# A change to a kernel

A Trainium2 kernel in Tile. Each change is traced through the code before it is run; then its result is given, and at the end why.

## The inputs

From the reference program:

~~~python
D_MODEL = 1024
BATCH = 1
SEQ = 256
DEPTH = 2
N_MEM = 256
D_MIX = D_MODEL
CONV_HEADS = 4
CONV_DIM = D_MIX // 4
CONV_WIDTH = 3
REC_HEADS = 4
REC_DIM = D_MIX // 2
REC_HEAD_DIM = REC_DIM // REC_HEADS
REC_EXPAND = 128
REC_FDIM = REC_HEADS * REC_EXPAND
CHUNK = 64
POOL_DIM = D_MIX - CONV_DIM - REC_DIM
POOL_WINDOWS = (2, 4, 8, 16)
POOL_GROUP = POOL_DIM // len(POOL_WINDOWS)
D_IN = 3 * CONV_DIM + 2 * REC_FDIM + 2 * REC_DIM + POOL_DIM
CA_HEADS = 4
CA_HEAD_DIM = D_MODEL // CA_HEADS
D_FF = 2816
ALPHA = (2.0 * DEPTH) ** 0.25
BETA = (8.0 * DEPTH) ** -0.25
LN_EPS = 1e-5
RMS_EPS = 1e-6
HEAD_DIM = 64
ROPE_THETA = 10000.0
EPS = 1e-6
Q_BLOCK = 128
A_HEADS = 4
MOBA_BLOCK = 256
MOBA_TOPK = 3
B_HEADS = 8
B_KV_HEADS = 2
WINDOW = 128
C_HEADS = 4
C_HALF = HEAD_DIM // 2
N_BRANCH = 3
CONV_W = 3
A_W = A_HEADS * HEAD_DIM
B_QW = B_HEADS * HEAD_DIM
B_KVW = B_KV_HEADS * HEAD_DIM
C_W = C_HEADS * HEAD_DIM
IN_COLS = sum(IN_SIZES)
_drawn_inputs = setup_inputs
def setup_inputs(seed=0):
    out = dict(first_inputs(seed))
    for name, value in second_inputs(seed + 1).items():
        if name != "x":
            out[name + "_2"] = value
    return out
def setup_inputs(seed=0):
    import zlib
    import numpy as np
    out = dict(_drawn_inputs(seed))
    spreads = {}
    factors = {'rec_norm_g': 8.0,
     'pool_scale': 8.0,
     'attn_norm_2': 2.759,
     'qn_a_2': 8.0,
     'kn_a_2': 8.0,
     'qn_b_2': 8.0,
     'kn_b_2': 8.0,
     'sinks_2': 5.985,
     'qn_c_2': 6.21,
     'kn_c_2': 5.924,
     'lam_k1_2': 6.246,
     'subln_2': 4.83,
     'mlp_norm_2': 3.692,
     'conv_b_2': 6.39}
    for name, (base, spread) in spreads.items():
        noise = np.random.default_rng([zlib.crc32(name.encode()), seed]).standard_normal(out[name].shape)
        drawn = base * np.exp(spread * noise) if base else spread * noise
        out[name] = __import__('jax').numpy.asarray(drawn.astype(out[name].dtype))
    for name, factor in factors.items():
        out[name] = (out[name] * factor).astype(out[name].dtype)
    return out
~~~

## The kernel

This version passes the check below. Parts that the changes do not touch are left out, as marked.

~~~python
from contextlib import ExitStack
import numpy as np
import concourse.bass as bass
import concourse.tile as tile
from concourse import mybir
from concourse.masks import make_identity
F32 = mybir.dt.float32
F32R = mybir.dt.float32r
U8 = mybir.dt.uint8
AF = mybir.ActivationFunctionType
OP = mybir.AluOpType
AX = mybir.AxisListType
PSUM = bass.MemoryType.PSUM
D = 1024
DEPTH = 2
DFF = 2816
NC_FF = DFF // 256
ALPHA = (2.0 * DEPTH) ** 0.25
POOL_WINDOWS = (2, 4, 8, 16)
FFN_DEPTH, MLP_DEPTH = 3, 4
LEVELS = (1, 2, 4, 8, 16)
NEG = -1.0e30
LAM_INIT = [0.8 - 0.6 * float(np.exp(-0.3 * i)) for i in range(DEPTH)]
MIX_ORDER = (0, 1, 6, 7, 2, 3, 4, 5)
def _slabs(w, kts=None):
    k, n = w.shape
    kts = list(range(k // 128)) if kts is None else list(kts)
    t = w.reshape(k // 128, 128, n // 512, 512)[kts]
    t = t.reshape(len(kts) // 2, 2, 128, n // 512, 512).transpose(3, 0, 2, 1, 4)
    return t.reshape(-1, 128, 1024)
def _slabs256(w):
    return w.reshape(2, 4, 128, 256).transpose(0, 2, 1, 3).reshape(2, 128, 1024)
def _ffn_order(depth):
    order = [("G", c) for c in range(depth)]
    for c in range(NC_FF):
        order.append(("D", c))
        if c + depth < NC_FF:
            order.append(("G", c + depth))
    return order
def _ffn_slabs(gate, up, down, depth):
    k = gate.shape[0]
    both = np.concatenate([gate.reshape(k, NC_FF, 1, 256), up.reshape(k, NC_FF, 1, 256)], axis=2)
    g = _slabs(both.reshape(k, NC_FF * 512)).reshape(NC_FF, 4, 128, 1024)
    d = down.reshape(NC_FF, 2, 128, 1024)
    return np.concatenate([(g if kind == "G" else d)[c] for kind, c in _ffn_order(depth)], axis=0)
def _qb_perm():
    cols = []
    for j in range(4):
        for h in (j, 4 + j):
            cols.extend(range(64 * h, 64 * h + 64))
    return np.array(cols)
# ... lines 52 to 86 left out
    def cols(v):
        return np.swapaxes(v.reshape(DEPTH, -1, 128), 1, 2)
# ... lines 89 to 101 left out
    def sw(v):
        h = v.shape[1] // 2
        return np.concatenate([v[:, h:], v[:, :h]], axis=1)
# ... lines 105 to 129 left out
    def rope(dim):
        inv = 1.0 / (f(10000.0) ** (np.arange(0, dim, 2, dtype=f) / f(dim)))
        ang = np.arange(256, dtype=f)[:, None] * inv.astype(f)[None, :]
        c, s = np.cos(ang).astype(f), np.sin(ang).astype(f)
        return np.concatenate([c, c], axis=1), np.concatenate([-s, s], axis=1)
# ... lines 135 to 140 left out
class Chain:
    def __init__(self, kern, gen):
        self.k, self.gen, self.ready, self.done = kern, gen, kern.t, False
    def step(self):
        k = self.k
# ... lines 146 to 148 left out
        except StopIteration:
            d, self.done = None, True
        if d is None or self.done:
            self.ready = max(k.mark, k.t)
        elif isinstance(d, At):
            self.ready = max(d, k.t)
        elif isinstance(d, float):
            self.ready = k.t + d
        else:
            self.ready = max(k.t, k.when[d.tensor.name])
        k.mark = outer
class Seg:
    def __init__(self, units, deps=None, post=None):
        self.units, self.deps, self.post = units, deps, post
class Engine:
    def __init__(self, kern, key, eng):
        self.k, self.key, self.eng = kern, key, eng
    def __getattr__(self, name):
        fn = getattr(self.eng, name)
        def call(*args, **kw):
            r = fn(*args, **kw)
            self.k.issued(self.key, name, [a for a in list(args) + list(kw.values()) if hasattr(a, "tensor")],
                          kw.get("accum_out") is not None)
            return r
        return call
class Engines:
    def __init__(self, kern, nc):
        self.tensor = Engine(kern, "pe", nc.tensor)
        self.scalar = Engine(kern, "act", nc.scalar)
        self.vector = Engine(kern, "dve", nc.vector)
        self.gpsimd = Engine(kern, "pool", nc.gpsimd)
        self.sync = Engine(kern, "sp", nc.sync)
class Kernel:
    LAG = 3
    RAW = 4
    SLACK = 0.6
    SLOTS = 42
    LATENCY = {"pe": 0.25, "act": 0.25, "dve": 0.2, "pool": 0.25}
    def __init__(self, ctx, tc, ins, out, nblocks, debug=None):
        self.tc, self.ins, self.out = tc, ins, out
        self.raw_nc = tc.nc
        self.nc = Engines(self, tc.nc)
        self.debug = debug
        self.nblocks = nblocks
        self.small = ctx.enter_context(tc.tile_pool(name="small", bufs=1))
        self.big = ctx.enter_context(tc.tile_pool(name="big", bufs=self.SLOTS))
        self.mid = ctx.enter_context(tc.tile_pool(name="mid", bufs=12))
        self.banks = ctx.enter_context(tc.tile_pool(name="banks", bufs=8, space=PSUM))
        ctx.enter_context(tc.manual_schedule())
        self.mark = 0.0
        self.free = dict.fromkeys(("pe", "act", "dve", "pool", "sp", "dma"), 0.0)
        self.when = {}
        self.read = {}
        self.by = {}
        self.psum = set()
        self.chains = []
        self.raw = {}
        self.blk = {}
        self.uses = {}
        self.nload = 0
        self.nprep = 0
        self.live = 0
        self.ring = 12
        self.nblk = 0
        self.used = 0
        self.half = ([], [])
        self.pos = [0, 0]
        self.ends = []
        self.todo = None
    def b4(self, name, dtype=F32):
        return self.big.tile([128, 1024], dtype, tag="b", name=name)
    def k2(self, name, dtype=F32):
        return self.mid.tile([128, 512], dtype, tag="m", name=name)
    def tiny(self, shape, name, bufs=2, dtype=F32, tag=None):
        return self.small.tile(shape, dtype, tag=tag or name, name=name, bufs=bufs)
    def bank(self, name):
        t = self.banks.tile([128, 512], F32, tag="p", name=name)
        self.psum.add(t.tensor.name)
        return t
    @property
    def t(self):
        return self.free["pe"]
    @t.setter
    def t(self, v):
        self.free["pe"] = v
    def issued(self, key, name, aps, accum):
        names = [a.tensor.name for a in aps]
        start = self.free[key]
        if name == "dma_start":
            start = max(self.free["dma"], self.t, self.when.get(names[1], 0.0))
            size = 4e-6 * float(np.prod(aps[0].shape))
            self.free["dma"] = start + size / 0.33
            end = start + 2.0 + size / 0.33
            self.when[names[0]] = end
            return
        for n in names:
            if self.by.get(n) != key:
                start = max(start, self.when.get(n, 0.0))
        start = max(start, self.read.get(names[0], 0.0))
        size = max(int(np.prod(a.shape[1:])) for a in aps)
        ptr = sum(1 for a in aps[1:] if int(np.prod(a.shape[1:])) == 1) if size > 1 else 0
        if key == "pe":
            n = int(np.prod(aps[2].shape[1:])) if name == "matmul" else 256
            if name == "matmul" and aps[1].dtype == F32:
                n *= 4
            dur = 0.0026 + n / 2400.0
        elif key == "act":
            dur = (size + 80) / 1200.0 + 0.093 * (ptr + accum)
        elif key == "dve":
            fast = name in ("tensor_scalar", "tensor_copy") and names[1] not in self.psum
            cyc = size * (0.5 if fast else 8.0 if name == "reciprocal" else 1.0)
            dur = (cyc + 68 + 62 * ptr) / 960.0
        else:
            dur = 0.3 + 0.165 * size
        end = start + dur
        self.free[key] = end
        for n in names[1:]:
            self.read[n] = max(end, self.read.get(n, 0.0))
        end += self.LATENCY[key]
        self.when[names[0]] = max(end, self.when.get(names[0], 0.0))
        self.by[names[0]] = key
        self.mark = max(self.mark, end)
    def load_more(self, most=None):
        while self.nload < min(self.nblocks, most or self.nprep + self.RAW):
            n = self.nload
            self.raw[n] = self.b4("raw")
            self.nc.sync.dma_start(self.raw[n], self.ins["w_stream"][n])
            self.nload += 1
    def prep_one(self):
# ... lines 278 to 281 left out
        raw = self.raw.pop(n)
        for e in ("act", "dve"):
            self.free[e] = max(self.free[e], self.t - 1.0)
        mark = self.mark
        nc.scalar.activation(hi, raw, AF.Copy)
# ... lines 287 to 292 left out
    def prep_more(self):
        while self.nprep < self.nblocks and self.live < self.ring:
            spare = self.nprep - self.used
            if spare >= 5 and self.free["dve"] > self.t + 0.3:
                break
            self.prep_one()
    def take(self, k):
        b = list(range(self.nblk, self.nblk + k))
        self.nblk += k
        return b
    def spawn(self, gen):
        c = Chain(self, gen)
        self.chains.append(c)
        return c
    def pump(self, slack=0.0):
        again, any_ = True, False
        while again:
            again = False
            for c in list(self.chains):
                while not c.done and c.ready + slack <= self.t:
                    c.step()
                    again = any_ = True
                if c.done and c in self.chains:
                    self.chains.remove(c)
        self.prep_more()
        return any_
    def idle(self, until=None):
        nxt = [c.ready for c in self.chains]
        if until is not None:
            nxt.append(until)
        assert nxt, ("nothing left to wait for", self.pos, self.live, self.ring, self.nprep, self.nblocks)
        self.t = max(self.t + 0.01, min(nxt))
        self.pump()
    def finish(self, c):
        while not c.done:
            self.idle()
    def run(self, hf, seg):
# ... lines 330 to 333 left out
        for i, (b, off, n, xf, out, start, stop) in enumerate(seg.units):
            while b not in self.blk:
                self.prep_one()
            self.used = max(self.used, b + 1)
            hi, lo = self.blk[b]
            xh, xl = xf()
            o = out()
            nc.tensor.matmul(o, xh, hi[:, off:off + n], start=start, stop=False)
            nc.tensor.matmul(o, xl, hi[:, off:off + n], start=False, stop=False)
            nc.tensor.matmul(o, xh, lo[:, off:off + n], start=False, stop=stop)
            if last[b] == i:
                self.uses[b] = self.uses.get(b, 0) + 1
                if self.uses[b] == 2:
                    del self.blk[b]
                    self.live -= 1
            if seg.post and i == len(seg.units) - 1:
                seg.post()
            self.pump(self.SLACK)
    def target(self):
        left = self.ends[self.pos[0]] - self.pos[0]
        return self.LAG if left <= self.LAG else 1
    def phase(self, a, b, free=False):
        assert len(a) == len(b)
        end = len(self.half[0]) + len(a)
        if free:
            end += 99
        self.ends.extend([end] * len(a))
        self.half[0].extend(a)
        self.half[1].extend(b)
    def peek(self, hf):
        while self.pos[hf] >= len(self.half[hf]):
            if self.todo is None or hf == 1:
                return None
            if next(self.todo, None) is None:
                self.todo = None
        return self.half[hf][self.pos[hf]]
    def startable(self, hf, seg):
# ... lines 371 to 376 left out
        if b1 >= self.nprep and self.live + b1 + 1 - self.nprep > self.ring:
            return None
        while b0 >= self.nprep:
            self.prep_one()
        end = max(end, self.when[self.blk[b0][1].tensor.name])
# ... lines 382 to 384 left out
    def main(self, program):
        self.todo = program
        while True:
            self.pump(self.SLACK)
            a, b = self.peek(0), self.peek(1)
            if a is None and b is None:
# ... lines 391 to 413 left out
            def out(cell=cell):
                if "p" not in cell:
                    cell["p"] = self.bank("lin")
                return cell["p"]
# ... lines 418 to 423 left out
    def transposes(self, src, n, k=None):
        tp = self.bank("tp")
        for j in range(n):
            self.nc.tensor.transpose(tp[:, 128 * j:128 * j + 128], src(j), self.ident)
        return tp
    def split(self, xt, j0, ps, n):
        nc = self.nc
        xh = xt[:, 0, j0:j0 + n, :].rearrange("p a b -> p (a b)")
        xl = xt[:, 1, j0:j0 + n, :].rearrange("p a b -> p (a b)")
        nc.scalar.activation(xh, ps, AF.Copy)
        nc.vector.tensor_tensor(xl, ps, xh.bitcast(F32), OP.subtract)
    def split_scaled(self, xt, j0, ps, g, n):
        nc = self.nc
        y = self.k2("ys")[:, 0:128 * n]
        v = lambda a: a.rearrange("p (a b) -> p a b", a=n)
        nc.vector.tensor_tensor(v(y), v(ps), g[:, :, None].to_broadcast([128, n, 128]), OP.mult)
        xh = xt[:, 0, j0:j0 + n, :].rearrange("p a b -> p (a b)")
        xl = xt[:, 1, j0:j0 + n, :].rearrange("p a b -> p (a b)")
        nc.scalar.activation(xh, y, AF.Copy)
        nc.vector.tensor_tensor(xl, y, xh.bitcast(F32), OP.subtract)
    def new_xt(self, name):
        return [self.b4(name, F32R).rearrange("p (s k t) -> p s k t", s=2, k=4) for _ in range(2)]
    @staticmethod
    def xget(xt):
        return lambda k: (xt()[k // 4][:, 0, k % 4, :], xt()[k // 4][:, 1, k % 4, :])
    def rsqrt(self, v, n):
        self.nc.gpsimd.tensor_tensor(v, v, self.neghalf[:, :n], OP.pow)
    def to_xt(self, src, xt, q):
        tp = self.transposes(lambda j: src[:, 512 * q + 128 * j:512 * q + 128 * j + 128], 4)
        self.split(xt[q], 0, tp, 4)
    def setup(self):
        nc, ins, sm = self.nc, self.ins, self.small
# ... lines 456 to 460 left out
        self.ident = sm.tile([128, 128], F32, name="ident")
        make_identity(nc, self.ident)
        self.neghalf = sm.tile([128, 16], F32, name="neghalf")
        nc.vector.memset(self.neghalf, -0.5)
        def const(key, shape, dtype=F32):
            t = sm.tile(shape, dtype, name=key)
            nc.gpsimd.dma_start(t, ins[key])
            return t
# ... lines 469 to 471 left out
        for hf in range(2):
# ... lines 473 to 480 left out
    def consts1(self):
# ... lines 482 to 490 left out
        for l in range(DEPTH):
            c = self.small.tile([128, 12], F32, name=f"cols1{l}")
            self.nc.sync.dma_start(c, ins["cols1"][l])
            self.cols1.append(c)
        rl = self.small.tile([128, DEPTH, 4], F32, name="reclb")
# ... lines 496 to 500 left out
    def lower_bound(self, rl):
        nc = self.nc
        t = self.small.tile([128, 6, 4], F32, name="lbt")
# ... lines 504 to 516 left out
    def load_gb(self, idx):
        g, b = self.b4("lng"), self.b4("lnb")
        src = self.ins["ln_gb"]
        for t, j in ((g, 0), (b, 1)):
            self.nc.sync.dma_start(t, bass.AP(tensor=src.tensor, offset=src.offset + (2 * idx + j) * D,
                                                ap=[[0, 128], [1, D]]))
        return g, b
    def layer_norm(self, hf, banks, scale, gb, cols=None):
# ... lines 525 to 551 left out
    def feed(self, hf, src, m, cols=None):
        nc = self.nc
        xt = self.xt[hf] = self.new_xt("x")
        def out(j):
            tp = self.transposes(lambda i: src[:, 512 * j + 128 * i:512 * j + 128 * i + 128], 4)
            if cols is None:
                self.split(xt[j], 0, tp, 4)
            else:
                self.split_scaled(xt[j], 0, tp, cols[:, 4 * j:4 * j + 4], 4)
        def rest():
            yield m[1]
            out(1)
            if cols is not None:
                rs = self.rs[hf] = self.tiny([128, 1], "rs", 4)
                nc.scalar.activation(self.b4("sqx"), src, AF.Square, accum_out=rs)
                nc.vector.tensor_scalar(rs, rs, 1.0 / D, 1e-6, OP.mult, OP.add)
                self.rsqrt(rs, 1)
# ... lines 569 to 571 left out
    def then(self, hf, gen):
        self.next[hf] = [None, None]
        self.next[hf][0] = self.spawn(gen)
    def hidden(self, hf, ps, hts):
        nc = self.nc
        g = self.k2("hid")
        sg, hid = g[:, 0:256], g[:, 256:512]
        nc.scalar.activation(sg, ps[:, 0:256], AF.Silu)
        nc.vector.tensor_tensor(hid, sg, ps[:, 256:512], OP.mult)
        yield None
        tp = self.transposes(lambda j: hid[:, 128 * j:128 * j + 128], 2)
        ht = self.k2("ht", F32R).rearrange("p (s k t) -> p s k t", s=2, k=2)
        self.split(ht, 0, tp[:, 0:256], 2)
        hts.append(ht)
# ... lines 586 to 592 left out
        for hf in range(2):
# ... lines 594 to 597 left out
            def acc(j, accs=accs):
                if j not in accs:
                    accs[j] = self.bank("down")
                return accs[j]
# ... lines 602 to 605 left out
                    def out(cell=cell):
                        if "p" not in cell:
                            cell["p"] = self.bank("gu")
                        return cell["p"]
# ... lines 610 to 620 left out
                            def post(hf=hf, c=c, cell=cell, hc=hc, hts=hts):
                                hts[c] = []
                                hc[c] = self.spawn(hidden(hf, cell.pop("p"), hts[c], c))
# ... lines 624 to 635 left out
                        def post(hf=hf, accs=accs):
                            finish(hf, [accs.pop(0), accs.pop(1)])
# ... lines 638 to 641 left out
    def ready(self, hf):
        return self.next[hf][:1]
    def ready2(self, hf):
        return self.next[hf]
    def on_x(self, hf):
        return [lambda: self.ready(hf), lambda: self.ready2(hf)]
    def ffn(self, idx, cols=None):
        gb = self.load_gb(idx)
        def finish(hf, banks):
            self.then(hf, self.layer_norm(hf, banks, 2.0, gb, cols))
        yield from self.ffn_phase(lambda hf, ps, hts, c: self.hidden(hf, ps, hts), finish, FFN_DEPTH)
# ... lines 653 to 688 left out
        def done_out(hf):
            def f(c, ps):
                banks[hf].append(ps)
                if c == 1:
                    self.then(hf, self.layer_norm(hf, banks[hf], 1.0, gb))
            return f
        def deps(hf):
            return [lambda: [chains.get(("c", hf))], lambda: [chains.get(("r", hf))]]
# ... lines 697 to 699 left out
    def load_pool(self, l):
        self.wpool = self.tiny([64, 4, 128], "wpool", 1, tag="sh2")
        self.nc.gpsimd.dma_start(self.wpool, self.ins["pool_w"][l])
    def new_mix(self, hf):
        if self.mix[hf] is None:
            self.mix[hf] = self.new_xt("mix")
        return self.mix[hf]
    def scores(self, hf, l, zfq):
        nc = self.nc
        def v4(t, o):
            return t[:, o:o + 512].rearrange("p (h t) -> p h t", h=4)
# ... lines 711 to 724 left out
        S = v4(sa, 0)
        nc.vector.memset(sa[:, :512], 0.0)
        q, k = v4(qk, 0), v4(qk, 512)
        def product(out, m=None):
            for j in range(4):
                nc.tensor.matmul(out[:, 128 * j:128 * j + 128], k[:, j, :], q[:, j, :], start=True, stop=True)
        def keep(ps, lev):
            mk = self.levels[:, 128 * lev:128 * lev + 128][:, None, :].to_broadcast([128, 4, 128])
            nc.vector.copy_predicated(S, mk, ps.rearrange("p (h t) -> p h t", h=4))
# ... lines 734 to 737 left out
        at = At(self.mark)
# ... lines 739 to 778 left out
    def recur(self, hf, l, chains, vg):
        nc = self.nc
        yield from self.wait(chains, [("s", hf)])
        yield vg[hf]
        r = self.rec[hf]
        S = r["S"]
# ... lines 785 to 790 left out
        on = self.b4("on")
# ... lines 792 to 863 left out
        def mem_in(mh):
            mt[mh] = self.new_xt("memt")
            yield tok[mh]
            for q in range(2):
                self.to_xt(tok[mh], mt[mh], q)
        mc = [self.spawn(mem_in(mh)) for mh in range(2)]
        def k_chain(mh, c, kt):
            yield kt
            tp = self.transposes(lambda j: kt[:, 128 * j:128 * j + 128], 4)
            if self.kT[c] is None:
                self.kT[c] = self.b4("kT").rearrange("p (a s) -> p a s", a=4)
            nc.scalar.activation(self.kT[c][:, :, 128 * mh:128 * mh + 128],
                                 tp.rearrange("p (a s) -> p a s", a=4), AF.Copy)
        def done_k(mh):
            def f(c, ps):
                kt = self.b4("ktok")
                nc.scalar.activation(kt[:, :512], ps, AF.Copy)
                kch[mh, c] = self.spawn(k_chain(mh, c, kt))
            return f
        def done_v(mh, c):
            def f(_, ps):
                if c == 0:
                    self.v[mh] = self.b4("v")
                nc.scalar.activation(self.v[mh][:, 512 * c:512 * c + 512], ps, AF.Copy)
                self.vch.add((mh, c))
            return f
# ... lines 890 to 894 left out
        def more_v(c):
            bl = self.take(4)
            self.phase(*[self.linear(self.xget(lambda mh=mh: mt[mh]), 1, bl, done_v(mh, c)) for mh in range(2)])
# ... lines 898 to 900 left out
    def cross(self, l):
# ... lines 902 to 905 left out
        def attend(hf, c, qt):
# ... lines 907 to 920 left out
            nc.vector.tensor_reduce(mx[:, 0:2], ps.rearrange("p (e s) -> p e s", e=2), axis=AX.X, op=OP.max)
            nc.vector.tensor_scalar(mx[:, 2:4], mx[:, 0:2], -1.0 / 16, None, OP.mult)
            p = self.b4("cap")
            for e in range(2):
                s = slice(256 * e, 256 * e + 256)
                nc.scalar.activation(p[:, s], ps[:, s], AF.Exp, bias=mx[:, 2 + e:3 + e], scale=1.0 / 16,
                                     accum_out=mx[:, 4 + e:5 + e])
            nc.vector.reciprocal(mx[:, 4:6], mx[:, 4:6])
            for e in range(2):
                s = slice(256 * e, 256 * e + 256)
                nc.vector.tensor_scalar(p[:, s], p[:, s], mx[:, 4 + e:5 + e], None, OP.mult)
            yield None
            tp = self.transposes(lambda j: p[:, 128 * j:128 * j + 128], 4)
            pT = p[:, 512:]
            nc.scalar.activation(pT, tp, AF.Copy)
            yield None
            while not {(0, c), (1, c)} <= self.vch:
                yield 0.3
            ps = self.bank("po")
# ... lines 940 to 950 left out
        def done_q(hf):
            def f(c, ps):
                qt = self.b4("qt")
                nc.scalar.activation(qt[:, :512], ps, AF.Copy)
                ch[hf, c] = self.spawn(attend(hf, c, qt))
            return f
        bl = self.take(8)
        self.phase(*[self.linear(self.xget(lambda hf=hf: self.xt[hf]), 2, bl, done_q(hf),
                                 self.on_x(hf)) for hf in range(2)])
        yield True
        self.more_v(1)
        yield True
        gb = self.load_gb(4 * l + 2)
        bl = self.take(8)
        banks = [[], []]
        def done_o(hf):
            def f(c, ps):
                banks[hf].append(ps)
                if c == 1:
                    self.then(hf, self.layer_norm(hf, banks[hf], 1.0, gb))
            return f
        self.phase(*[self.linear(self.xget(lambda hf=hf: self.ot[hf]), 2, bl, done_o(hf),
                                 [lambda hf=hf, c=c: [ch.get((hf, c))] for c in range(2)]) for hf in range(2)])
        yield True
    def consts2(self):
        nc, ins = self.nc, self.ins
        self.amask = self.const("amask", [128, 256])
        self.rope = []
        for hf in range(2):
            t = self.tiny([128, 192], f"rope{hf}", 2, tag="sh4")
            nc.gpsimd.dma_start(t, ins["rope"][hf])
            self.rope.append(t)
        self.cols2 = []
        for l in range(DEPTH):
            t = self.small.tile([128, 17], F32, name=f"cols2{l}")
            nc.gpsimd.dma_start(t, ins["cols2"][l])
            self.cols2.append(t)
    def consts2_layer(self, l):
        nc, ins = self.nc, self.ins
        self.conv2 = self.tiny([128, NC_FF * 16], "conv2", bufs=2)
        nc.gpsimd.dma_start(self.conv2, ins["conv2"][l])
        rows = self.tiny([128, 776], "rows2", 1, tag="sh1")
        src = ins["rows2"]
        nc.gpsimd.dma_start(rows, bass.AP(tensor=src.tensor, offset=src.offset + l * 776, ap=[[0, 128], [1, 776]]))
        self.rows2 = rows
        self.tab = {}
        tabs = {k: self.tiny([128, 2, 2, 2, w], f"tab{k}", 1, tag=tag)
                for k, w, tag in (("a", 64, "sh2"), ("b", 64, "sh3"), ("c", 32, "sh5"))}
        for hf in range(2):
# ... lines 1000 to 1007 left out
        o = 640
        self.sinks = rows[:, o:o + 8]
        lt = self.tiny([128, 2, 32], "lamt", bufs=1)
        lq = rows[:, o + 8:o + 72].rearrange("p (a d) -> p a d", a=2)
        lk = rows[:, o + 72:o + 136].rearrange("p (a d) -> p a d", a=2)
        nc.vector.tensor_tensor(lt, lq, lk, OP.mult)
        ls = self.tiny([128, 3], "lams", bufs=1)
        nc.vector.tensor_reduce(ls[:, 0:2], lt, axis=AX.X, op=OP.add)
        nc.scalar.activation(ls[:, 0:2], ls[:, 0:2], AF.Exp)
        nc.vector.tensor_tensor(ls[:, 2:3], ls[:, 1:2], ls[:, 0:1], OP.subtract)
        nc.vector.tensor_scalar(ls[:, 2:3], ls[:, 2:3], LAM_INIT[l], None, OP.subtract)
        self.neglam = ls[:, 2:3]
        sg = self.tiny([128, 1], "sublng", bufs=1)
        nc.vector.tensor_scalar(sg, self.cols2[l][:, 16:17], 1.0 - LAM_INIT[l], None, OP.mult)
        self.subg = sg
    def residual(self, hf, banks, cols, scale=None):
# ... lines 1024 to 1035 left out
        if cols is None:
            nc.sync.dma_start(self.out[128 * hf:128 * hf + 128, :], x)
            return
        yield from self.feed(hf, x, m, cols)
    def head_norm_rope(self, hf, ps, nh, w, tabs, out):
        nc = self.nc
        n = nh * w
        tmp = self.b4("rt")
        sq, t = tmp[:, :n], tmp[:, 512:512 + n]
        ss = self.tiny([128, 16], "hss")
        nc.scalar.activation(sq, ps, AF.Square, scale=self.rs[hf])
        nc.vector.tensor_reduce(ss[:, :nh], sq.rearrange("p (h d) -> p h d", h=nh), axis=AX.X, op=OP.add)
        nc.vector.tensor_scalar(ss[:, :nh], ss[:, :nh], 1.0 / w, 1e-6, OP.mult, OP.add)
        self.rsqrt(ss[:, :nh], nh)
        yield None
        nc.vector.tensor_scalar(ss[:, :nh], ss[:, :nh], self.rs[hf], None, OP.mult)
        v = lambda a: a.rearrange("p (h d) -> p h d", h=nh)
        nc.vector.tensor_tensor(v(t), v(ps), ss[:, :nh, None].to_broadcast([128, nh, w]), OP.mult)
        hw = w // 2
        for (h0, h1, tb) in tabs:
            m = h1 - h0
            tt, sw, oo = v(t)[:, h0:h1], v(sq)[:, h0:h1], v(out)[:, h0:h1]
            cb = tb[:, 0, :][:, None, :].to_broadcast([128, m, w])
            sb = tb[:, 1, :][:, None, :].to_broadcast([128, m, w])
            nc.vector.tensor_tensor(oo, tt, cb, OP.mult)
            nc.vector.tensor_tensor(sw[:, :, :hw], tt[:, :, hw:], sb[:, :, :hw], OP.mult)
            nc.vector.tensor_tensor(sw[:, :, hw:], tt[:, :, :hw], sb[:, :, hw:], OP.mult)
            nc.vector.tensor_tensor(oo, oo, sw, OP.add)
    def mixer2(self, l):
        nc = self.nc
        self.qk2 = [{}, {}]
        self.v2 = [None, None]
        self.hrs = [None, None]
        self.gate = [[None] * 3 for _ in range(2)]
        self.yt = [None, None]
        ch = {}
        def tab(kind, hf, qk):
            return self.tab[kind, hf][:, :, qk, :]
        def qk_chain(hf, ps, nh, w, tabs, key, kb=False):
            o = self.b4("qkr")
            n = nh * w
            yield from self.head_norm_rope(hf, ps, nh, w, tabs, o[:, :n])
            yield None
            tp = self.transposes(lambda j: o[:, 128 * j:128 * j + 128], n // 128)
            tl, o0 = {"a": (0, 0), "qb": (0, 512), "c": (1, 0), "kb": (1, 512)}[key]
            if tl not in self.qk2[hf]:
                self.qk2[hf][tl] = self.b4("qkT")
            dst = self.qk2[hf][tl][:, o0:o0 + n]
            nc.scalar.activation(dst, tp[:, :n], AF.Copy)
            self.qk2[hf][key] = dst
        def done(hf):
            def f(c, ps):
                if c == 5:
                    self.hrs[hf] = self.tiny([128, 1], "hrs", 4)
                    nc.vector.tensor_scalar(self.hrs[hf], self.rs[hf], 0.5, None, OP.mult)
                if c == 0:
                    ch["qa", hf] = self.spawn(qk_chain(hf, ps, 8, 64, [(0, 4, tab("a", hf, 0)), (4, 8, tab("a", hf, 1))], "a"))
                elif c == 1:
                    self.v2[hf] = self.b4("v2")
                    nc.scalar.activation(self.v2[hf][:, 0:256], ps[:, 0:256], AF.Copy, scale=self.rs[hf])
                    nc.scalar.activation(self.v2[hf][:, 256:384], ps[:, 384:512], AF.Copy, scale=self.rs[hf])
# ... lines 1097 to 1116 left out
        for hf in range(2):
# ... lines 1118 to 1121 left out
            def out(cell=cell):
                if "p" not in cell:
                    cell["p"] = self.bank("lin")
                return cell["p"][:, 0:256]
# ... lines 1126 to 1130 left out
        self.phase(*both)
        yield True
        wb = self.take(8)
        self.mg = [None, None]
        mch = {}
        self.mt2 = [None, None]
        def merge_chain(hf):
            yield self.mg[hf]
            self.mt2[hf] = self.new_xt("mt2")
            for q in range(2):
                self.to_xt(self.mg[hf], self.mt2[hf], q)
        both = []
        for hf in range(2):
            segs = []
            yf = self.xget(lambda hf=hf: self.yt[hf])
            for n in range(2):
                cell = {}
                def out(br, cell=cell):
                    if br not in cell:
                        cell[br] = self.bank("br")
                    return cell[br]
# ... lines 1152 to 1166 left out
                def deps(br, hf=hf):
                    return [ch.get((b, hf)) for b in br]
                def mk(k, br, k0, k1, n=n, yf=yf, out=out):
                    return (wb[4 * n + k // 2], 512 * (k % 2), 512, lambda k=k: yf(k),
                            lambda br=br: out(br), k == k0, k == k1)
# ... lines 1172 to 1175 left out
        self.phase(*both)
        yield True
        bl = self.take(8)
        banks = [[], []]
        def done_out(hf):
            def f(c, ps):
                banks[hf].append(ps)
                if c == 1:
                    self.then(hf, self.residual(hf, banks[hf], self.cols2[l][:, 8:16], 0.5))
            return f
        self.phase(*[self.linear(self.xget(lambda hf=hf: self.mt2[hf]), 2, bl, done_out(hf),
                                 [lambda hf=hf: [mch.get(hf)]] * 2) for hf in range(2)])
        yield True
    def new_yt(self, hf):
        if self.yt[hf] is None:
            self.yt[hf] = self.new_xt("yt")
        return self.yt[hf]
    def wait(self, ch, keys):
        while not all(k in ch and ch[k].done and ch[k].ready <= self.t for k in keys):
            yield 0.3
    def group_scores(self, hf, heads, q, k, window):
        nc = self.nc
        nk = 128 * (hf + 1)
        ps = self.bank("as")
        for i, (r0, nr, qc, kc) in enumerate(heads):
            for kh in range(hf + 1):
                nc.tensor.matmul(ps[:, nk * i + 128 * kh:nk * i + 128 * kh + 128],
                                 q[r0:r0 + nr, qc:qc + 128], k[kh][r0:r0 + nr, kc:kc + 128],
                                 start=True, stop=True)
        n = len(heads)
        p3 = ps[:, :n * nk].rearrange("p (h s) -> p h s", h=n)
        own = p3[:, :, 128 * hf:128 * hf + 128]
        nc.vector.tensor_tensor(own, own, self.amask[:, 0:128][:, None, :].to_broadcast([128, n, 128]), OP.add)
        if window and hf:
            pv = p3[:, :, 0:128]
            nc.vector.tensor_tensor(pv, pv, self.amask[:, 128:256][:, None, :].to_broadcast([128, n, 128]), OP.add)
        return p3
    def pv(self, hf, p3, n, w, vcol):
        nc = self.nc
        nk = hf + 1
        tiles = [(i, kh) for i in range(n) for kh in range(nk)]
        pT = self.b4("pT")
        for g in range(0, len(tiles), 4):
            grp = tiles[g:g + 4]
            tp = self.transposes(lambda j: p3[:, grp[j][0], 128 * grp[j][1]:128 * grp[j][1] + 128], len(grp))
            nc.scalar.activation(pT[:, 128 * g:128 * (g + len(grp))], tp[:, :128 * len(grp)], AF.Copy)
        yield None
        ps = self.bank("pvo")
        for x, (i, kh) in enumerate(tiles):
            nc.tensor.matmul(ps[:, w * i:w * i + w], pT[:, 128 * x:128 * x + 128],
                             self.v2[kh][:, vcol(i):vcol(i) + w], start=(kh == 0), stop=(kh == nk - 1))
        self.po = ps
    def y_out(self, hf, on, kt0, n, g=None):
        yield None
        tp = self.transposes(lambda j: on[:, 128 * j:128 * j + 128], n)
        yt = self.new_yt(hf)
        if g is None:
            self.split(yt[kt0 // 4], kt0 % 4, tp[:, 0:128 * n], n)
        else:
            self.split_scaled(yt[kt0 // 4], kt0 % 4, tp[:, 0:128 * n], g, n)
    def softmax_group(self, p3, n, nk, scale, sink=None, norm=True):
        nc = self.nc
        p = self.b4("pe")
        pv = p[:, :n * nk].rearrange("p (h s) -> p h s", h=n)
        mx = self.tiny([128, 24], "amx", bufs=4)
        m, nm, sm, sk = mx[:, 0:n], mx[:, 4:4 + n], mx[:, 8:8 + n], mx[:, 12:12 + n]
        nc.vector.tensor_reduce(m, p3, axis=AX.X, op=OP.max)
        if sink is None:
            nc.vector.tensor_scalar(nm, m, -scale, None, OP.mult)
        else:
            nc.vector.scalar_tensor_tensor(m, m, scale, sink, OP.mult, OP.max)
            nc.vector.tensor_scalar(nm, m, -1.0, None, OP.mult)
            nc.vector.tensor_tensor(sk, sink, m, OP.subtract)
            nc.scalar.activation(sk, sk, AF.Exp)
        for i in range(n):
            nc.scalar.activation(pv[:, i, :], p3[:, i, :], AF.Exp, bias=nm[:, i:i + 1], scale=scale,
                                 accum_out=sm[:, i:i + 1])
        if sink is not None:
            nc.vector.tensor_tensor(sm, sm, sk, OP.add)
        nc.vector.reciprocal(sm, sm)
        return pv, sm
    def head_out(self, on, po, slots, sm):
        n, st = len(slots), slots[1] - slots[0] if len(slots) > 1 else 1
        o = on.rearrange("p (h d) -> p h d", d=64)[:, slots[0]:slots[-1] + 1:st]
        self.nc.vector.tensor_tensor(o, po[:, :64 * n].rearrange("p (h d) -> p h d", h=n),
                                     sm[:, :, None].to_broadcast([128, n, 64]), OP.mult)
    def attn_a(self, hf, ch):
        yield from self.wait(ch, [("qa", 0), ("qa", hf)])
        nk = 128 * (hf + 1)
        q = self.qk2[hf][0]
        ks = [self.qk2[j][0] for j in range(hf + 1)]
        on = self.k2("aon")[:, 0:256]
        for b in range(2):
            p3 = self.group_scores(hf, [(64 * b, 64, 128 * t, 256 + 128 * t) for t in range(2)], q, ks, False)
            pv, sm = self.softmax_group(p3, 2, nk, 0.125)
            yield None
            yield from self.pv(hf, pv, 2, 64, lambda i: 64 * (2 * i + b))
            self.head_out(on, self.po, [b, 2 + b], sm)
        yield from self.y_out(hf, on, 4, 2)
    def attn_b(self, hf, ch):
        yield from self.wait(ch, [("kb", 0), ("kb", hf), ("qb", hf)])
        nk = 128 * (hf + 1)
        q = self.qk2[hf][0][:, 512:]
        ks = [self.qk2[j][1][:, 512:640] for j in range(hf + 1)]
        on = self.k2("bon")
        n = 4 if hf == 0 else 2
        for t0 in range(0, 4, n):
            for b in range(2):
                p3 = self.group_scores(hf, [(64 * b, 64, 128 * t, 0) for t in range(t0, t0 + n)], q, ks, True)
                pv, sm = self.softmax_group(p3, n, nk, 0.125, self.sinks[:, 4 * b + t0:4 * b + t0 + n])
                yield None
                yield from self.pv(hf, pv, n, 64, lambda i: 256 + 64 * b)
                self.head_out(on, self.po, [2 * t + b for t in range(t0, t0 + n)], sm)
        yield from self.y_out(hf, on, 0, 4)
    def attn_c(self, hf, ch):
        nc = self.nc
        yield from self.wait(ch, [("qc", 0), ("qc", hf)])
        nk = 128 * (hf + 1)
        q = self.qk2[hf][1]
        ks = [self.qk2[j][1] for j in range(hf + 1)]
        on = self.k2("con")[:, 0:256]
        for h in range(4):
            p3 = self.group_scores(hf, [(32 * h, 32, 128 * t, 256 + 128 * t) for t in range(2)], q, ks, False)
            pv, sm = self.softmax_group(p3, 2, nk, 32 ** -0.5)
            nc.vector.tensor_scalar(sm[:, 1:2], sm[:, 1:2], self.neglam, None, OP.mult)
            nc.vector.tensor_scalar(pv[:, 0, :], pv[:, 0, :], sm[:, 0:1], None, OP.mult)
            nc.vector.scalar_tensor_tensor(pv[:, 0, :], pv[:, 1, :], sm[:, 1:2], pv[:, 0, :], OP.mult, OP.add)
            yield None
            yield from self.pv(hf, pv, 1, 64, lambda i: 384 + 64 * h)
            nc.scalar.activation(on[:, 64 * h:64 * h + 64], self.po[:, :64], AF.Copy)
        v = on.rearrange("p (h d) -> p h d", h=4)
        sq = self.k2("csq")[:, 0:256].rearrange("p (h d) -> p h d", h=4)
        ss = self.tiny([128, 4], "css")
        nc.vector.tensor_tensor(sq, v, v, OP.mult)
        nc.vector.tensor_reduce(ss, sq, axis=AX.X, op=OP.add)
        nc.vector.tensor_scalar(ss, ss, 1.0 / 64, 1e-6, OP.mult, OP.add)
        self.rsqrt(ss, 4)
        nc.vector.tensor_tensor(v, v, ss[:, :, None].to_broadcast([128, 4, 64]), OP.mult)
        yield from self.y_out(hf, on, 6, 2, self.subg)
    def mlp(self, l, last):
        nc = self.nc
        edge = {}
        cv = self.conv2.rearrange("p (c j k) -> p c j k", c=NC_FF, j=4)
        def hidden(hf, ps, hts, c):
            u = self.b4("u")
            nc.scalar.activation(u[:, :512], ps, AF.Copy, scale=self.rs[hf])
            yield u
            while hf == 1 and c not in edge:
                yield 0.3
            tp = self.transposes(lambda j: u[:, 128 * j:128 * j + 128], 4)
# ... lines 1326 to 1334 left out
            if hf == 0:
                e = self.tiny([128, 4, 2], "edge", bufs=6)
                nc.vector.tensor_copy(e, t4[:, :, 126:128])
                edge[c] = e
            else:
                e = edge.pop(c)
                x = self.tiny([128, 4, 3], "edgx", bufs=2)
                nc.vector.tensor_tensor(x[:, :, 0:2], e, w[:, :, 0:1].to_broadcast([128, 4, 2]), OP.mult)
                nc.vector.tensor_tensor(x[:, :, 2], e[:, :, 1], w[:, :, 1], OP.mult)
# ... lines 1344 to 1346 left out
            s = self.k2("ms")[:, 0:256].rearrange("p (j t) -> p j t", j=2)
            nc.scalar.activation(s, y[:, 0:2, :], AF.Silu)
            nc.vector.tensor_tensor(s, s, y[:, 2:4, :], OP.mult)
            yield None
# ... lines 1351 to 1354 left out
        def finish(hf, banks):
            self.then(hf, self.residual(hf, banks, None if last else self.cols2[l + 1][:, 0:8]))
        yield from self.ffn_phase(hidden, finish, MLP_DEPTH)
    def build(self):
        self.setup()
        self.spawn(self.consts1())
        self.main(self.program())
        for hf in range(2):
            self.finish(self.next[hf][0])
    def program(self):
        for l in range(DEPTH):
            self.ring = 12
            yield from self.ffn(4 * l)
            self.ring = 11
            yield from self.mixer(l)
            yield from self.cross(l)
            self.ring = 12
            if l < DEPTH - 1:
                yield from self.ffn(4 * l + 3)
        self.consts2()
        self.consts2_layer(0)
        yield from self.ffn(4 * DEPTH - 1, self.cols2[0][:, 0:8])
        for l in range(DEPTH):
            self.ring = 9
            yield from self.mixer2(l)
            self.ring = 12
            yield from self.mlp(l, l == DEPTH - 1)
            if l + 1 < DEPTH:
                self.consts2_layer(l + 1)
def _body(tc, ins, out, nblocks, debug=None):
    with ExitStack() as ctx:
        Kernel(ctx, tc, ins, out, nblocks, debug).build()
def kernel(**inputs):
    import concourse.bacc as _bacc
    from concourse.bass_utils import run_bass_kernel_spmd as _run
    arrays = _pack({k: np.asarray(v) for k, v in inputs.items()})
    nc = _bacc.Bacc("TRN2", target_bir_lowering=False, num_devices=1)
    ins = {k: nc.dram_tensor(f"in_{k}_dram", a.shape, mybir.dt.from_np(a.dtype), kind="ExternalInput").ap()
           for k, a in arrays.items()}
    out = nc.dram_tensor("out_0_dram", (256, D), F32, kind="ExternalOutput").ap()
    with tile.TileContext(nc) as tc:
        _body(tc, ins, out, arrays["w_stream"].shape[0])
    r = _run(nc, [{f"in_{k}_dram": a for k, a in arrays.items()}], core_ids=[0])
    return r.results[0]["out_0_dram"].reshape(1, 256, D)
~~~

## The check

Each version is built for the chip and then run in the instruction-level simulator with its race detector on. The run must end, and the outputs must be finite and agree with the reference within bounds. A version can fail by a data race, a semaphore race, a deadlock, NaN or inf, wrong values, a read of memory that it has not written, or a refusal by the build. The simulator fills memory that was never written with NaN and refuses most reads of bytes that still belong to an earlier tile. Tile gives a tile its slot at its first write; tiles of one tag take their slots in the order in which the code first writes them, while other ready work may be reordered; a deadlock over slots is found when the kernel is built.

## Change 1, to the kernel above

~~~diff
--- before.py
+++ after.py
@@ -182,6 +182,7 @@
     LAG = 3
     RAW = 4
     SLACK = 0.6
+    HOLDS = 5
     SLOTS = 42
     LATENCY = {"pe": 0.25, "act": 0.25, "dve": 0.2, "pool": 0.25}
     def __init__(self, ctx, tc, ins, out, nblocks, debug=None):
@@ -215,6 +216,7 @@
         self.pos = [0, 0]
         self.ends = []
         self.todo = None
+        self.holds = 0
     def b4(self, name, dtype=F32):
         return self.big.tile([128, 1024], dtype, tag="b", name=name)
     def k2(self, name, dtype=F32):
@@ -1074,7 +1076,9 @@
         def qk_chain(hf, ps, nh, w, tabs, key, kb=False):
             o = self.b4("qkr")
             n = nh * w
+            self.holds += 1
             yield from self.head_norm_rope(hf, ps, nh, w, tabs, o[:, :n])
+            self.holds -= 1
             yield None
             tp = self.transposes(lambda j: o[:, 128 * j:128 * j + 128], n // 128)
             tl, o0 = {"a": (0, 0), "qb": (0, 512), "c": (1, 0), "kb": (1, 512)}[key]
@@ -1196,6 +1200,9 @@
     def group_scores(self, hf, heads, q, k, window):
         nc = self.nc
         nk = 128 * (hf + 1)
+        while self.holds >= self.HOLDS:
+            yield 0.3
+        self.holds += 1
         ps = self.bank("as")
         for i, (r0, nr, qc, kc) in enumerate(heads):
             for kh in range(hf + 1):
@@ -1247,9 +1254,12 @@
             nc.vector.tensor_scalar(nm, m, -1.0, None, OP.mult)
             nc.vector.tensor_tensor(sk, sink, m, OP.subtract)
             nc.scalar.activation(sk, sk, AF.Exp)
+        yield None
         for i in range(n):
             nc.scalar.activation(pv[:, i, :], p3[:, i, :], AF.Exp, bias=nm[:, i:i + 1], scale=scale,
                                  accum_out=sm[:, i:i + 1])
+        self.holds -= 1
+        yield None
         if sink is not None:
             nc.vector.tensor_tensor(sm, sm, sk, OP.add)
         nc.vector.reciprocal(sm, sm)
@@ -1266,8 +1276,8 @@
         ks = [self.qk2[j][0] for j in range(hf + 1)]
         on = self.k2("aon")[:, 0:256]
         for b in range(2):
-            p3 = self.group_scores(hf, [(64 * b, 64, 128 * t, 256 + 128 * t) for t in range(2)], q, ks, False)
-            pv, sm = self.softmax_group(p3, 2, nk, 0.125)
+            p3 = yield from self.group_scores(hf, [(64 * b, 64, 128 * t, 256 + 128 * t) for t in range(2)], q, ks, False)
+            pv, sm = yield from self.softmax_group(p3, 2, nk, 0.125)
             yield None
             yield from self.pv(hf, pv, 2, 64, lambda i: 64 * (2 * i + b))
             self.head_out(on, self.po, [b, 2 + b], sm)
@@ -1281,8 +1291,8 @@
         n = 4 if hf == 0 else 2
         for t0 in range(0, 4, n):
             for b in range(2):
-                p3 = self.group_scores(hf, [(64 * b, 64, 128 * t, 0) for t in range(t0, t0 + n)], q, ks, True)
-                pv, sm = self.softmax_group(p3, n, nk, 0.125, self.sinks[:, 4 * b + t0:4 * b + t0 + n])
+                p3 = yield from self.group_scores(hf, [(64 * b, 64, 128 * t, 0) for t in range(t0, t0 + n)], q, ks, True)
+                pv, sm = yield from self.softmax_group(p3, n, nk, 0.125, self.sinks[:, 4 * b + t0:4 * b + t0 + n])
                 yield None
                 yield from self.pv(hf, pv, n, 64, lambda i: 256 + 64 * b)
                 self.head_out(on, self.po, [2 * t + b for t in range(t0, t0 + n)], sm)
@@ -1295,8 +1305,8 @@
         ks = [self.qk2[j][1] for j in range(hf + 1)]
         on = self.k2("con")[:, 0:256]
         for h in range(4):
-            p3 = self.group_scores(hf, [(32 * h, 32, 128 * t, 256 + 128 * t) for t in range(2)], q, ks, False)
-            pv, sm = self.softmax_group(p3, 2, nk, 32 ** -0.5)
+            p3 = yield from self.group_scores(hf, [(32 * h, 32, 128 * t, 256 + 128 * t) for t in range(2)], q, ks, False)
+            pv, sm = yield from self.softmax_group(p3, 2, nk, 32 ** -0.5)
             nc.vector.tensor_scalar(sm[:, 1:2], sm[:, 1:2], self.neglam, None, OP.mult)
             nc.vector.tensor_scalar(pv[:, 0, :], pv[:, 0, :], sm[:, 0:1], None, OP.mult)
             nc.vector.scalar_tensor_tensor(pv[:, 0, :], pv[:, 1, :], sm[:, 1:2], pv[:, 0, :], OP.mult, OP.add)
~~~

### Trace

1. The hunks in order.
- `HOLDS = 5`, `self.holds = 0`: Python-side counter, no memory.
- `qk_chain`: `holds += 1` and `-= 1` around `head_norm_rope`, which reads a PSUM bank `ps` of tag "p" (8 slots).
- `group_scores`: becomes a generator and spins with `yield 0.3` while `holds >= 5`, then counts one hold before `self.bank("as")`.
- `softmax_group`: a `yield None` before the Exp loop, `holds -= 1` and a second `yield None` after it. Touches "pe" (tag "b", 42 slots), "amx" (tag "amx", `bufs=4`), and bank "as".
- `attn_a`, `attn_b`, `attn_c`: calls become `yield from`.

No instruction, operand or shape is new. Only emission order and tile lifetimes change.

2. Are the generators consumed correctly? All three printed callers use `yield from`, and `return p3` and `return pv, sm` hand values back through it. `yield 0.3` meets the float branch of `step`, and `yield None` sets `ready = max(k.mark, k.t)`. The lambdas over `b` and `h` belong to each chain's own frame. `self.po` is set at the end of `pv` and read by `head_out` or the Copy with no yield between, so it cannot be overwritten by another chain.

3. Can the counter stall the emitter? Each increment in `group_scores` is matched in `softmax_group` after one `yield None`. Each in `qk_chain` is matched after the one yield in `head_norm_rope`. No holder waits on `holds`, so the count falls and the spin ends.

4. PSUM, tag "p", 8 slots. Before, "as" was written and fully read within one step. Now it lives across the first new yield, from the score matmuls to the Exp loop. The gate admits a new "as" only at count 4 or lower, so at most 5 counted banks exist at admission. `qk_chain` increments without a gate, and only from its first step, though its bank is already written. Uncounted banks are "lin", "br", "tp" and "pvo"; the last two live within one step. Five held, one or two "lin" and one transient make 7 or 8. With `cell[br]`, several "br" banks per half could exceed that, but their lines are left out. This is tight and not shown to overflow.

5. The tile "amx". `mx = self.tiny([128, 24], "amx", bufs=4)` gives tag "amx" four slots. Its first write is the DVE `tensor_reduce(m, p3, ...)`. Its last read is `sm` in `head_out` for a and b, and the `tensor_scalar` lines after the softmax for c. In a and b, `head_out` comes after the `yield None` in the caller and the `yield None` inside `pv`.

6. Lifetime before the change. For a and b, "amx" lived across two yields. For c, the reduce, Exp, reciprocal and three scaling lines all lay in one step, so its tile lived across none. The chains that could hold one across a yield were a0, a1, b0 and b1, each with one tile at a time. Four holders plus a c step would need a fifth slot, so even the passing code has no margin in the worst case. It fits only because that emission never has all four a and b chains inside a group when a c chain steps.

7. Lifetime after the change. For a and b the tile lives across four yields: before Exp, after Exp, in the caller, and inside `pv`. For c it lives across two. Six chains (a, b, c for `hf` 0 and 1) can each hold one. Does the gate cap them at four? It does not, for two reasons. The cap is 5. Also `holds -= 1` falls straight after the Exp loop, while "amx" stays live to the reciprocal and `head_out`, so the counter follows the bank and not this tile.

8. One emission by hand. a0 writes amx slot 1 (holds 1), b0 slot 2 (holds 2), a1 slot 3 (holds 3), and c0 slot 4 (holds 4). b1 tests `4 >= 5`, which is false, passes, and emits its reduce into a fifth "amx". That write needs a release. Every live tile still has DVE readers emitted later, at least `nc.vector.reciprocal(sm, sm)`. The kernel is traced under `tc.manual_schedule()`, and the Trainium skill, in "PSUM — Partial Sum Buffer", states that the VectorE queue is strict FIFO. A fifth reduce placed ahead of those reciprocals waits on a release that needs instructions behind it. That is a slot cycle, and the build finds such cycles.

9. Could reordering of ready work dissolve it? If a0's later work could pass b1's reduce, a0 would finish and free slot 1. That work first writes new tiles, among them "pT" of tag "b", and "tp" and "pvo" of tag "p". Within a tag, first writes keep code order. b1's "as" precedes them in tag "p" and needs only a free bank, so that tag does not block at once. b1's "pe" is first written at its Exp loop, which needs `nm` from the stuck "amx". If b1's Exp step is emitted before a0's `pv`, then a0's "pT" follows b1's "pe" in tag "b". a0 then cannot reach `head_out`. In the emission of step 8 each chain is only at its first yield, so b1's Exp comes about one round later and a0's "pT" three yields later. a0, b0 and a1 stay blocked. c0 needs no new tile before its last "amx" read, so under free reordering it could release a slot. Under a fixed DVE order it cannot.

10. Does the overlap reach five? The spawn points of the attention chains are in left-out lines of `mixer2`, and the timing comes from `issued`, so the count cannot be run exactly. The printed work is a: 2 groups per half, b: 2 for `hf=0` and 4 for `hf=1`, c: 4 per half, all over two layers. The chains share the DVE and ACT clocks, and each added yield returns control to `pump`, which steps the other ready chains. The gate binds only when five counted banks coexist. Some of those five can be `qk_chain` holds, but five attention holds mean five "amx" tiles, and chains past Exp add uncounted ones.

11. Tag "b". "pe" is still first written at the Exp loop and now lives one more yield. With `ring = 9`, raw tiles, xt, qkT, v2, gates and yt are live, and the total cannot be formed from the printed lines. More overlapping "pe" and "pT" tiles add pressure on 42 slots, with the same failure kind.

12. Races and values. Instructions and operands are unchanged. Tile orders the DVE mask add, the DVE reduce and the ACT Exp on bank "as" by its tracked dependencies. `sm` is written by `accum_out` before the reciprocal in code order. `self.sinks`, `self.neglam` and `self.subg` are rewritten only by `consts2_layer(l + 1)` after `mlp`. Stale reads and wrong numbers are not indicated.

13. Weighing. The only exposed failure is slot exhaustion. First is "amx": four slots, up to six holders, a gate of five that releases early. Second is PSUM at 7 or 8 of 8, then tag "b". None is certain, since the emission depends on unseen spawn points; a pass needs at most four "amx" tiles live at every step. The longer lifetimes make a fifth more likely than not, so the forecast is a slot deadlock reported at build.

Verdict before the run: it deadlocks (chance of passing: 40 in 100).

### Result

The version deadlocked.

~~~text
DeadlockException: Deadlock detected!
Tile amx_10800 (needed by I-10801, InstTensorReduce from kernel.py::169) is waiting for a slot of tag 'amx' (without tag= or offset=, a tile's tag is its name) of pool 'small' (bufs=4); all of that tag's slots are held by amx_10511, amx_10553, amx_10647, amx_10683.
If the tiles on a line above must be live at the same time, raise bufs= for their tag or give some of them another tag.
  line 1405, in kernel: with tile.TileContext(nc) as tc:
~~~

## Trying a fix

Step 8 found this fault: `amx_10800` is its fifth tile, `I-10801` the DVE reduce into `m`, and `amx_10511`, `amx_10553`, `amx_10647` and `amx_10683` hold the four slots. Six chains need six slots; only 16 of the 24 columns are used, so six fit the old bytes.

~~~diff
--- before.py
+++ after.py
@@ -1245,5 +1245,5 @@
         p = self.b4("pe")
         pv = p[:, :n * nk].rearrange("p (h s) -> p h s", h=n)
-        mx = self.tiny([128, 24], "amx", bufs=4)
+        mx = self.tiny([128, 16], "amx", bufs=6)
         m, nm, sm, sk = mx[:, 0:n], mx[:, 4:4 + n], mx[:, 8:8 + n], mx[:, 12:12 + n]
         nc.vector.tensor_reduce(m, p3, axis=AX.X, op=OP.max)
~~~

Each of six attention chains holds at most one `amx`, so six slots cover every order. With `n` at most 4, `sk` ends at column 16; six tiles of 64 bytes equal four of 96 per partition. The first fault may have hidden exhaustion of the eight PSUM banks, since five counted holds stand beside `lin`, `br` and `tp`, or of tag `b`. That is the main doubt; success is likelier. Chance of passing: 72 in 100.

The patched version deadlocked.

~~~text
DeadlockException: Deadlock detected!
Tile gate_15011 (needed by I-15012, InstActivation from kernel.py::169) is waiting for a slot of tag 'b' of pool 'big' (bufs=42); all of that tag's slots are held by gate_14537, gate_14619, gate_14780, gate_14846, h_9784, h_9912, pe_14917, pe_14953, qkT_13993, qkT_14099, qkT_14154, raw_14878, raw_14928, raw_14970, raw_14986, v2_13864, v2_14018, wh_14714, wh_14741, wh_14771, wh_14805, wh_14823, wh_14874, wh_14924, wh_14966, wh_14982, wl_14715, wl_14742, wl_14772, wl_14806, wl_14824, wl_14875, wl_14925, wl_14967, wl_14983, x_13674, x_13675, x_13786, x_13787, yt_14283, yt_14284, yt_14566.
If the tiles on a line above must be live at the same time, raise bufs= for their tag or give some of them another tag.
  line 1405, in kernel: with tile.TileContext(nc) as tc:
~~~

### A second try, on top of the first

The first fault is gone: `amx` no longer appears, and another shortage shows. `gate_15011` for `I-15012` finds all 42 slots of `b` held: 9 `wh`, 9 `wl`, 4 `raw`, 4 `gate`, 4 `x`, 3 `qkT`, 3 `yt`, 2 each of `h`, `v2` and `pe`. `self.ring = 9` lets weights take 18; the change's yields keep `pe` and the attention inputs live while later projections are emitted. Two more gates, the fourth `yt`, a third `pe` and a passing `pT` raise the other 24 to at most 29, so the weights must give up five. A ring of 6 gives up six. The ring, rather than the yields, is the place: prefetched pairs are not needed at once, and the change stays whole.

~~~diff
--- before.py
+++ after.py
@@ -1386,5 +1386,5 @@
         yield from self.ffn(4 * DEPTH - 1, self.cols2[0][:, 0:8])
         for l in range(DEPTH):
-            self.ring = 9
+            self.ring = 6
             yield from self.mixer2(l)
             self.ring = 12
~~~

The weights then hold at most 12 slots once the earlier ring drains, so the count at the failing gate falls to 36, and 41 at the counted peak. A two-block segment still fits in six; a half that is too far ahead likely waits by `startable`. Left-out scheduling lines could stall, and the shifted order could still exhaust PSUM or `b` elsewhere; a pass is somewhat likelier. Chance of passing: 62 in 100.

The patched version passed the check.

The run confirms that both shortages are cured for the check, though nothing ran on a chip. Six slots in the old bytes serve `amx`; `self.ring = 6` gives up weight prefetch and some lead between halves. No run tested 6 as the bound. "At most 29" is not a bound but an estimate: it counts three `pe` and one `pT`, while each of six chains can hold one or the other, and the `gate` lines and parts of `startable` are left out. Putting `pT` in the spare columns of `pe`, as `cross` does, would save the slot of `pT`, but no `pT` is among the 42 holders of the message, and this was not run.

## Why change 1 failed

A first write needs a free slot of its tag, as the message's wording shows; readers that must run behind the waiting write cannot free one. Before the change each c chain used up its "amx" inside one step, so only a0, a1, b0 and b1 carried one across a yield; the added yields let c0 and c1 carry one too, so up to six tiles can meet four slots. The second fault has the same rule over a shared budget: weights, raw tiles and chain tiles draw on tag "b", so `ring` must leave room for the chain tiles that are live at once.

On a chip. The build stops while the instructions are being ordered, so no program exists and nothing reaches a chip.

The trace in hindsight. Two statements are false by the printed code, though neither decided the verdict. Step 5 puts the last read of the c tile at the `tensor_scalar` lines, but it is the `scalar_tensor_tensor` that takes `sm[:, 1:2]`. Step 9 says that c0 needs no new tile before its last "amx" read, but at its first yield c0 has still to run its Exp loop, which first writes its own "pe" of tag "b". Steps 7 and 8 decided it. The first result settles step 10: five "amx" tiles do coincide. Step 8's chain order was illustrative. Step 11 foresaw the second fault, which step 13 ranked behind PSUM. The PSUM pressure of step 4 did not stop the patched version, though its smaller ring can change the emission.

To carry over. When yields are added inside cooperative chains that emit Tile code, count for every tag the tiles live across a yield, chain by chain, and those that the running step adds, against that tag's `bufs`, together with whatever else draws on it, such as a weight ring. A throttle counter protects only tiles whose last read precedes its decrement, and only if its cap leaves room in the slots.
